# A change to a kernel

A Trainium2 kernel in Tile. Each change is traced through the code before it is run; then its result is given, and at the end why.

## The inputs

From the reference program:

~~~python
D_MODEL = 1024
BATCH = 1
SEQ = 1024
DEPTH = 1
GDN_HEADS = 4
GDN_DK = 128
GDN_DV = 128
GDN_CONV = 4
GDN_CHUNK = 64
NSA_HEADS = 8
NSA_KV_HEADS = 2
NSA_DH = 64
CMP_BLOCK = 32
CMP_STRIDE = 16
CMP_HIDDEN = 256
SEL_BLOCK = 64
SEL_TOPK = 16
SEL_Q_BLOCK = 64
WINDOW = 512
WIN_Q_BLOCK = 128
FORCE_SCORE = 1e9
D_FF = 2816
FFN_CONV = 3
DN_ALPHA = (2 * DEPTH) ** 0.25
DN_BETA = (8 * DEPTH) ** -0.25
LN_EPS = 1e-5
RMS_EPS = 1e-6
GDN_QK = GDN_HEADS * GDN_DK
GDN_VW = GDN_HEADS * GDN_DV
NSA_QW = NSA_HEADS * NSA_DH
NSA_KVW = NSA_KV_HEADS * NSA_DH
IN_SIZES = (GDN_QK, GDN_QK, GDN_VW, GDN_VW, GDN_HEADS, GDN_HEADS,
            NSA_QW, NSA_KVW, NSA_KVW, NSA_KVW, NSA_KVW, NSA_KVW, NSA_KVW, 3 * NSA_HEADS,
            2 * D_MODEL)
D_IN = sum(IN_SIZES)
IN_SPLIT = [int(v) for v in np.cumsum(IN_SIZES)[:-1]]
kernel_name = "hybrid_gdn_nsa_convffn_deepnorm"
~~~

The reference program's inputs, by name, type and shape:

~~~text
x: float32 [1, 1024, 1024]
w_in: float32 [1, 1024, 5408]
gdn_conv_w: float32 [1, 4, 1536]
gdn_a_log: float32 [1, 4]
gdn_dt_bias: float32 [1, 4]
gdn_norm_w: float32 [1, 128]
cmp_pos_k: float32 [1, 32, 64]
cmp_w1_k: float32 [1, 2048, 256]
cmp_w2_k: float32 [1, 256, 64]
cmp_pos_v: float32 [1, 32, 64]
cmp_w1_v: float32 [1, 2048, 256]
cmp_w2_v: float32 [1, 256, 64]
w_branch_gdn: float32 [1, 512, 1024]
w_branch_nsa: float32 [1, 512, 1024]
w_out: float32 [1, 1024, 1024]
ln1_g: float32 [1, 1024]
ln1_b: float32 [1, 1024]
w_up: float32 [1, 1024, 5632]
ffn_conv_w: float32 [1, 3, 5632]
w_down: float32 [1, 2816, 1024]
ln2_g: float32 [1, 1024]
ln2_b: float32 [1, 1024]
~~~

## The kernel

This version passes the check below. Parts that the changes do not touch are left out, as marked.

~~~python
import functools
import math
from contextlib import ExitStack
import concourse.bass as bass
import concourse.tile as tile
from concourse import mybir
from concourse.masks import make_identity
from concourse._compat import with_exitstack
F32 = mybir.dt.float32
F32R = mybir.dt.float32r
BF = mybir.dt.bfloat16
I32 = mybir.dt.int32
AF = mybir.ActivationFunctionType
OP = mybir.AluOpType
AX = mybir.AxisListType
T = 1024
D = 1024
NT = T // 128
KT = D // 128
# ... lines 20 to 26 left out
WO2 = 1
Y0, Y1 = 16, 12
WOS = [4, 5, 6, 7, 8, 9, 10, 11]
# ... lines 30 to 38 left out
        self.fn, self.deps, self.take, self.give = fn, [d for d in deps if d is not None], list(take), list(give)
# ... lines 40 to 43 left out
class Plan:
# ... lines 45 to 49 left out
    def add(self, eng, dur, fn, deps=(), take=(), give=(), seq=False, lat=None, due=None, node=False, grow=(), prio=0):
# ... lines 51 to 71 left out
    def run(self):
# ... lines 73 to 75 left out
        for i, n in enumerate(self.nodes):
# ... lines 77 to 118 left out
HS = (slice(0, 512), slice(512, 1024))
# ... lines 120 to 124 left out
def hybrid_block_kernel(ctx: ExitStack, tc: tile.TileContext, x, w_in, gdn_conv_w, gdn_a_log,
# ... lines 126 to 129 left out
    PE, V, A, G = nc.tensor, nc.vector, nc.scalar, nc.gpsimd
# ... lines 131 to 135 left out
    stream = ctx.enter_context(tc.tile_pool(name="stream", bufs=3))
    small = ctx.enter_context(tc.tile_pool(name="small", bufs=2))
    small.tile([128, 8], F32, name="pad", tag="pad", bufs=1)
    S6 = ctx.enter_context(tc.tile_pool(name="s6", bufs=6))
# ... lines 140 to 142 left out
    dram = ctx.enter_context(tc.tile_pool(name="dram", bufs=1, space=bass.MemoryType.DRAM))
# ... lines 144 to 147 left out
    def wtile():
        return stream.tile([128, 1024], F32, name="w", tag="w")
    def htile(tag):
        return stream.tile([128, 1024], F32R, name=tag, tag=tag)
    def split(w, n=1024):
        wh, wl = htile("wh"), htile("wl")
        A.activation(wh[:, :n], w[:, :n], AF.Copy)
        G.tensor_tensor(wl[:, :n], w[:, :n], wh[:, :n].bitcast(F32), op=OP.subtract)
        return wh, wl
    def load_cols(w, c0, nk, n=128):
        t = wtile()
# ... lines 159 to 168 left out
    for hf in range(2):
        for p in "hl":
            xT[p, hf] = S6.tile([128, KT, 512], F32R, name=f"xT{p}{hf}", tag="s")
# ... lines 172 to 187 left out
    vS = S6.tile([128, NT, 2, 4, 64], F32R, name="vS", tag="s")
# ... lines 189 to 194 left out
    for k0, nk in ((0, 3), (3, 3), (6, 2)):
        w = wtile()
# ... lines 197 to 201 left out
        wh, wl = split(w, nk * 288)
        for k in range(nk):
            vw.append((wh[:, k * 288:(k + 1) * 288], wl[:, k * 288:(k + 1) * 288]))
    for tt in range(2, NT):
        load_x(tt)
    def turn_x(tt):
        ps = big()
        for k in range(KT):
            PE.transpose(ps[:, k * 128:(k + 1) * 128], xi[tt][:, k * 128:(k + 1) * 128], ident)
        psv = ps.rearrange("p (k c) -> p k c", k=KT)
# ... lines 212 to 215 left out
    def v_group(tt):
        hf, o = tt // 4, (tt % 4) * 128
        ps = sm()[:, :288]
        for k in range(KT):
# ... lines 220 to 222 left out
            mm(ps, xl, vw[k][0], False, k == KT - 1)
# ... lines 224 to 268 left out
        ps = sm()
# ... lines 270 to 282 left out
        ps = sm()
# ... lines 284 to 292 left out
    V.tensor_scalar(gates, gates, 0.5, 0.5, op0=OP.mult, op1=OP.add)
    beta = ctile("beta", [NT, 4])
    A.activation(beta, sp[:, :, 24:28], AF.Tanh, scale=0.5)
    V.tensor_scalar(beta, beta, 0.5, 0.5, op0=OP.mult, op1=OP.add)
# ... lines 297 to 306 left out
    V.tensor_scalar(s1, s0, 1.0, None, op0=OP.add)
# ... lines 308 to 310 left out
    V.tensor_tensor(s2, s2, s3, op=OP.mult)
    V.tensor_scalar(s1, s1, 1.0, None, op0=OP.is_equal)
    V.tensor_tensor(s2, s2, s1, op=OP.add)
    V.tensor_tensor(s2, s2, s0, op=OP.mult)
    V.tensor_scalar(av, av, 0.0, None, op0=OP.max)
    V.tensor_tensor(s2, s2, av, op=OP.add)
# ... lines 317 to 324 left out
    ps = sm()
# ... lines 326 to 328 left out
    ps = sm()
# ... lines 330 to 332 left out
    V.tensor_tensor(egd, plv, gc, op=OP.subtract)
# ... lines 334 to 339 left out
    def half(ps, hf):
        return ps[hf] if isinstance(ps, tuple) else ps[:, HS[hf]]
    def chan_gen(ps, ws, xs):
        nk = len(ws)
        for hf in range(2):
            for k in range(nk):
                o = half(ps, hf)
                mm(o, ws[k][0], xs["h", hf][:, k, :], k == 0, False)
                yield
                mm(o, ws[k][0], xs["l", hf][:, k, :], False, False)
                yield
        for hf in range(2):
            for k in range(nk):
                mm(half(ps, hf), ws[k][1], xs["h", hf][:, k, :], False, k == nk - 1)
                yield
    def chan_mm(ps, ws, xs):
        for _ in chan_gen(ps, ws, xs):
            pass
    def ktiles(wh, wl, k0=0, k1=KT):
        return [(wh[:, k * 128:(k + 1) * 128], wl[:, k * 128:(k + 1) * 128]) for k in range(k0, k1)]
    def proj_gen(c0, use, halves=False):
        ws = ktiles(*split(load_cols(w_in, c0, KT)))
        ps = (sm(), sm()) if halves else big()
        yield from chan_gen(ps, ws, xT)
        use(ps)
    xin_cm.close()
    gA = S6.tile([128, 4, T], F32, name="gA", tag="s")
    summed, held = list(range(2 * KD)), []
    wsum = [[dram.tile([128, D], F32, name=f"wsum{r}_{k}") for k in range(KD)] for r in range(2)]
    sig = [dram.tile([128, T], F32, name=f"sig{j}") for j in range(16)]
    gd = tc.tile_pool(name="gdn", bufs=2)
    with gd as gp:
        def th_():
            return gp.tile([128, 512], F32, name="th", tag="th", bufs=3)
        def g5(tag, bufs=2):
# ... lines 375 to 379 left out
        def z_gen(j):
            def use(ps):
                for hs in HS:
# ... lines 383 to 388 left out
        def act_gen(i, h):
            j = 4 * i + h
            def use(ps):
                acc = gp.tile([128, T], F32, name="sil", tag="sil", bufs=4)
                for hs in HS:
# ... lines 394 to 403 left out
        def mix_gen(j):
            def use(ps):
                for hs in HS:
# ... lines 407 to 409 left out
                    nc.sync.dma_start(sig[j][:, hs], th)
            return proj_gen(C_MIX + j * 128, use)
        csl = [slice(c * 128, (c + 1) * 128) for c in range(4)]
        def pre(h, hf, st):
# ... lines 414 to 425 left out
            sq = g5("tmp", 3)
# ... lines 427 to 434 left out
            yield
            gb = g5("tmp", 3)
# ... lines 437 to 440 left out
            dS = g5("tmp", 3)
# ... lines 442 to 445 left out
            dT = g5("tmp", 3)
# ... lines 447 to 450 left out
            eg = g5("tmp", 3)
            A.activation(eg, v4(gr), AF.Exp)
            yield
# ... lines 454 to 490 left out
            yield
# ... lines 492 to 494 left out
            sq = g5("tmp", 3)
# ... lines 496 to 501 left out
            yield
# ... lines 503 to 507 left out
            yield
# ... lines 509 to 515 left out
            kb = g5("tmp", 3)
# ... lines 517 to 519 left out
            yield
            for b in (16, 32, 64):
# ... lines 522 to 526 left out
                yield
# ... lines 528 to 535 left out
                yield
                if b == 32:
# ... lines 538 to 541 left out
                    yield
# ... lines 543 to 548 left out
            yield
        def scan(h, hf, st):
# ... lines 551 to 553 left out
            for c in range(4):
# ... lines 555 to 563 left out
                yield
# ... lines 565 to 578 left out
                yield
            st["S"] = S
            sq = g5("tmp", 3)
# ... lines 582 to 588 left out
            os_ = g5("tmp", 3)
            V.tensor_tensor(os_, v4(o), bc(ms[:, 1]), op=OP.mult)
            yield
            yield
# ... lines 593 to 597 left out
            yield
# ... lines 599 to 604 left out
        with tc.manual_schedule(engines=MS):
# ... lines 606 to 619 left out
            for n, fills in enumerate(plan):
                cur = [e for e in ev if n <= e[0] < n + 1 or (n == 8 and e[0] >= 9)]
                total = 48 * len(fills)
                def chain(fills=fills):
                    for f in fills:
                        yield from f()
# ... lines 626 to 634 left out
    gmask_cm.close()
# ... lines 636 to 638 left out
    cp_cm = ctx.enter_context(ExitStack())
    cp = cp_cm.enter_context(tc.tile_pool(name="cp", bufs=1))
# ... lines 641 to 644 left out
    def q_tile(m, halves=False):
        def use(ps):
            for e in range(2):
                hd = m * 2 + e
                a, b = slice(e * 64, e * 64 + 64), slice(64 - e * 64, 128 - e * 64)
                for hs, p in zip(HS, ps) if halves else ((slice(0, T), ps),):
# ... lines 651 to 665 left out
    def comp_a(kind, st):
        CT = S2b.tile([128, 2, 16, 128], F32R, name=f"C{kind}", tag="s")
        st["C"] = CT
        def use(ps):
            pe = peT[kind]
            for a in range(2):
                C = Cf[:, "kv".index(kind), a, :]
# ... lines 673 to 687 left out
    def comp_b(kind, w1, w2, st):
# ... lines 689 to 692 left out
        for l4 in range(4):
            w = wtile()
            nc.sync.dma_start(w.rearrange("p (k c) -> p k c", k=4),
                              w1[l4 * 512:(l4 + 1) * 512].rearrange("(k p) c -> p k c", p=128))
            wh, wl = split(w)
            for l in range(4):
# ... lines 699 to 701 left out
                yield
                mm(hid, CT[:, 1, ll, :], wh[:, ws], False, False)
                yield
            for l in range(4):
                ll = l4 * 4 + l
                mm(hid, CT[:, 0, ll, :], wl[:, l * 256:(l + 1) * 256], False, ll == 15)
                yield
        t = cp.tile([128, 256], F32, name="ht", tag="c1", bufs=3)
        A.activation(t, hid, AF.Square)
        V.tensor_scalar(t, t, 0.044715, 1.0, op0=OP.mult, op1=OP.add)
        V.tensor_tensor(t, hid, t, op=OP.mult)
        A.activation(t, t, AF.Tanh, scale=math.sqrt(2.0 / math.pi))
        V.scalar_tensor_tensor(t, t, 1.0, hid, op0=OP.add, op1=OP.mult)
        st["t"], st["w2"] = t, w2s
    def comp_c(kind, st):
# ... lines 717 to 722 left out
        for _ in range(CY):
            yield
        o = sm()[:, :128]
        if kind == "k":
            for k in range(2):
                mm(o[:64], w2s[:, k, :], hT[:, k * 128:(k + 1) * 128], k == 0, k == 1)
            A.activation(khc[:64], o[:64], AF.Copy)
            A.activation(khc[64:], o[:64], AF.Copy)
            V.tensor_tensor(klc[:64], o[:64], khc[:64].bitcast(F32), op=OP.subtract)
            V.tensor_copy(klc[64:], klc[:64].bitcast(F32))
        else:
            for g in range(2):
                og = o[:64, g * 64:(g + 1) * 64]
                if g == 1:
                    for _ in range(CY):
                        yield
                for k in range(2):
                    mm(og, hT[:, k * 128 + g * 64:k * 128 + g * 64 + 64], w2s[:, k, :], k == 0, k == 1)
                A.activation(vC[:, g, g, :], og, AF.Copy)
                V.tensor_tensor(vC[:, g, 1 - g, :], og, vC[:, g, g, :].bitcast(F32), op=OP.subtract)
        yield
    def along(main, side, ratio=1):
        for _ in main:
            for _ in range(ratio):
                next(side, None)
        for _ in side:
            pass
    sk, sv = {}, {}
    kS = []
    with tc.manual_schedule(engines=MS):
        comp_a("k", sk)(kc_ps[0])
        B_k = comp_b("k", cmp_w1_k[0], cmp_w2_k[0], sk)
        B_v = comp_b("v", cmp_w1_v[0], cmp_w2_v[0], sv)
        def new_k():
            kS.append(S2b.tile([128, 2, 2, T], F32R, name=f"kS{len(kS)}", tag="s"))
        def new_q():
            qS.append(S2a.tile([128, 4, T], F32R, name="qS1", tag="s"))
        along(q_tile(0), iter(()))
        along(q_tile(1, True), iter(()))
        along(proj_gen(C_VC, comp_a("v", sv)), B_k)
        new_k()
        along(k_tile(0), iter(()))
        new_q()
        along(q_tile(2), B_v)
        new_k()
        along(k_tile(1), comp_c("k", sk))
        along(q_tile(3), comp_c("v", sv))
    am = stream.tile([128, 1024], F32R, name="am", tag="w")
    z0 = wtile()[:, :512]
    V.memset(z0, 0.0)
    dmask, fmask = am[:, 0:128], am[:, 128:256]
    cmask = am[:, 256:768].rearrange("p (t n) -> p t n", t=NT)
    asel(dmask, z0[:, :128], [[-1, 128]], OP.is_ge, -BIG, 0, 1)
    asel(fmask, z0[:, :128], [[1, 128]], OP.is_ge, -BIG, -1, -1)
    asel(cmask, z0.rearrange("p (t n) -> p t n", t=NT), [[128, NT], [-16, 64]], OP.is_ge, -BIG, -31, 1)
    oB = S6.tile([128, 4, T], F32, name="oB", tag="s")
    rot = [0]
    SCALE = "GGGA"
    def scale(p, r):
        e = SCALE[rot[0] % len(SCALE)]
        rot[0] += 1
        if e == "A":
            A.activation(p, p, AF.Copy, scale=r)
        elif e == "V":
            V.tensor_scalar(p, p, r, None, op0=OP.mult)
        else:
            G.tensor_tensor(p, p, r.to_broadcast([128, p.shape[1]]), op=OP.mult)
    def stats(t, g):
        st = small.tile([128, 3, 3, 4], F32, name="st", tag="st", bufs=3)
        return {"t": t, "g": g, "nm": st[:, 0], "su": st[:, 1], "rr": st[:, 2],
                "gt": gates[:, t, g * 12:g * 12 + 12].rearrange("p (r b) -> p b r", b=3)}
    def norm(s, b):
        V.reciprocal(s["rr"][:, b], s["su"][:, b])
        V.tensor_tensor(s["rr"][:, b], s["rr"][:, b], s["gt"][:, b], op=OP.mult)
    def score_steps(s, b):
        t, g = s["t"], s["g"]
        tq = slice(t * 128, t * 128 + 128)
        lo = max(0, t - 4) if b else 0
        n = (t + 1 - lo) * 128
        if t:
# ... lines 803 to 809 stand in the diff
        def heads(r0):
            ps = big()
            pv = ps.rearrange("p (m c) -> p m c", m=m)[:, :, :n]
            for i in range(m):
                q = qS[g][:, r0 + i, tq]
                for c0 in range(0, n, 512):
                    c1 = min(n, c0 + 512)
                    ks = slice(lo * 128 + c0, lo * 128 + c1)
                    mm(pv[:, i, c0:c1], q, kS[b][:, g, 0, ks], True, False)
                    mm(pv[:, i, c0:c1], q, kS[b][:, g, 1, ks], False, c1 < n and not (b and c0 == 0 and t >= 4))
                if b and t >= 4:
                    mm(pv[:, i, 0:128], identr, fmask, False, True)
                mm(pv[:, i, n - 128:n], identr, dmask, False, True)
            rs = slice(r0, r0 + m)
            nm, su = s["nm"][:, b + 1, rs], s["su"][:, b + 1, rs]
            V.reduce_max(nm, pv if m > 1 else pv[:, 0], axis=AX.X, negate=True)
            for i in range(m):
                A.activation(P[:, r0 + i, :n], pv[:, i], AF.Exp, bias=nm[:, i:i + 1], accum_out=su[:, i:i + 1])
        def fin():
            norm(s, b + 1)
            rr = s["rr"][:, b + 1]
            for r in range(4):
                scale(P[:, r, :n], rr[:, r:r + 1])
        return [lambda r0=r0: heads(r0) for r0 in range(0, 4, m)] + [fin]
    def cmp_scores(s):
        t, g = s["t"], s["g"]
        tq = slice(t * 128, t * 128 + 128)
        csv = sm()[:, :256].rearrange("p (r n) -> p r n", r=4)
        mm(csv, identr, cmask[:, t:t + 1, :].to_broadcast([128, 4, 64]), True, False)
        for r in range(4):
            mm(csv[:, r], qS[g][:, r, tq], khc[:, g * 64:g * 64 + 64], False, False)
            mm(csv[:, r], qS[g][:, r, tq], klc[:, g * 64:g * 64 + 64], False, r == 3)
        nm = s["nm"][:, 0]
        V.reduce_max(nm, csv, axis=AX.X, negate=True)
        V.tensor_scalar(nm, nm, 1e29, None, op0=OP.min)
        Pc = cp.tile([128, 4, 64], F32, name="Pc", tag="c1", bufs=3)
        V.tensor_tensor(Pc, csv, nm[:, :, None].to_broadcast([128, 4, 64]), op=OP.add)
        A.activation(Pc, Pc, AF.Exp)
        V.reduce_sum(s["su"][:, 0], Pc, axis=AX.X)
        V.tensor_scalar(s["su"][:, 0], s["su"][:, 0], 1e-30, None, op0=OP.max)
        norm(s, 0)
        G.tensor_tensor(Pc, Pc, s["rr"][:, 0, :, None].to_broadcast([128, 4, 64]), op=OP.mult)
        s["c"] = Pc
    def pv_pairs(s):
        t, g = s["t"], s["g"]
        todo = []
        for b in range(2):
            P, lo = s[b]
            for j in range(lo, t + 1):
                todo.append((P, (j - lo) * 128, 128, vS[:, j, b, 2 * g:2 * g + 2, :].rearrange("p s d -> p (s d)")))
            if b == 0:
                todo.append((s["c"], 0, 64, vC[:, g].rearrange("p s d -> p (s d)")))
# ... lines 862 to 868 stand in the diff
        def prod(i, vv, ph, pl):
            if i == 0:
                s["o"] = sm()
            mm(s["o"], vv, ph, i == 0, False)
            mm(s["o"], vv, pl, False, i == len(todo) - 1)
            if i == len(todo) - 1:
                fin()
        def pair(i0):
            tps = []
            for P, c0, n, _ in todo[i0:i0 + 2]:
                tp = sm()
                for r in range(4):
                    PE.transpose(tp[:n, r * 128:(r + 1) * 128], P[:, r, c0:c0 + n], ident)
                tps.append(tp)
            flush()
            for i, (tp, (_, _, n, vv)) in enumerate(zip(tps, todo[i0:i0 + 2])):
                x = htile(("wh", "wl")[i])
                ph, pl = x[:n, :512], x[:n, 512:]
                A.activation(ph, tp[:n], AF.Copy)
                V.tensor_tensor(pl, tp[:n], ph.bitcast(F32), op=OP.subtract)
                pend.append(functools.partial(prod, i0 + i, vv, ph, pl))
        return [functools.partial(pair, i) for i in range(0, len(todo), 2)], (t + 3) // 2
    def flush():
        while pend:
            pend.pop(0)()
    def weave(a, b):
        na, nb = len(a), len(b)
        ib = 0
        for i, f in enumerate(a):
            f()
            while ib < nb and ib * na < (i + 1) * nb:
                b[ib]()
                ib += 1
        for f in b[ib:]:
            f()
    def down_sums():
        if held:
            b, k, cs = held.pop()
            for o, x, y in ((0, 1, 0), (1, 3, 1), (3, 3, 0), (2, 2, 3)):
                G.tensor_tensor(b[:, o], b[:, x], b[:, y], op=OP.subtract)
            for r in range(2):
                nc.sync.dma_start(wsum[r][k].rearrange("p (h c) -> p h c", h=2)[:, :, cs], b[:, 2 * r:2 * r + 2, :])
        if summed:
            k, c = divmod(summed.pop(0), 2)
            cs = slice(c * 256, c * 256 + 256)
            b = wtile().rearrange("p (b c) -> p b c", b=4)
            for r in range(2):
                src = w_down[(k + KD * r) * 128:(k + KD * r + 1) * 128, :].rearrange("p (h c) -> p h c", h=2)
                nc.sync.dma_start(b[:, 2 * r:2 * r + 2, :], src[:, :, cs])
            held.append((b, k, cs))
    pend = []
    pairs, n0 = [], 0
    oT, wab, sg = {}, {}, {}
    def split_high(src, nm_, pool, engines):
        hi = oT[nm_, "hi"] = pool.tile([128, 4, T], F32R, name=f"o{nm_}h", tag="s")
        for hf, hs in enumerate(HS):
            oT[nm_, "h", hf] = hi[:, :, hs]
            for k in range(4):
                if engines[k % len(engines)] is V:
                    V.tensor_copy(hi[:, k, hs], src[:, k, hs])
                else:
                    A.activation(hi[:, k, hs], src[:, k, hs], AF.Copy)
    def split_low(src, nm_, pool, engine):
        hi = oT[nm_, "hi"]
        lo = pool.tile([128, 4, T], F32R, name=f"o{nm_}l", tag="s")
        for hf, hs in enumerate(HS):
            oT[nm_, "l", hf] = lo[:, :, hs]
            for k in range(4):
                engine.tensor_tensor(lo[:, k, hs], src[:, k, hs], hi[:, k, hs].bitcast(F32), op=OP.subtract)
    def load_ab(j, get):
        jc = slice(j * 128, j * 128 + 128)
        wh, wl = htile("wh"), htile("wl")
        full = get() if get is wtile else None
        for i in range(2):
            w = full[:, HS[i]] if full is not None else get()
            wv = w.rearrange("p (k c) -> p k c", c=128)
            if i == 0:
                nc.sync.dma_start(wv, w_a.rearrange("(k p) c -> p k c", p=128)[:, :, jc])
            else:
                for g in range(2):
                    nc.sync.dma_start(wv[g * 64:g * 64 + 64],
                                      w_b[g * 256:(g + 1) * 256, jc].rearrange("(r d) c -> d r c", d=64))
            A.activation(wh[:, HS[i]], w, AF.Copy)
            G.tensor_tensor(wl[:, HS[i]], w, wh[:, HS[i]].bitcast(F32), op=OP.subtract)
        wab[j] = wh, wl
    with tc.manual_schedule(engines=MS):
        for t, g in UNITS:
            s = stats(t, g)
            down_sums()
            if (t, g) == (0, 0):
                split_high(gA, "A", S6, [A, V])
            if (t, g) == (0, 1):
                load_ab(0, wtile)
                split_low(gA, "A", S6, G)
            weave(score_steps(s, 0), pairs[:n0])
            cmp_scores(s)
            if t > 2:
                down_sums()
            weave(score_steps(s, 1), pairs[n0:])
            pairs, n0 = pv_pairs(s)
        def branch(j, i):
            ps = big()
# ... lines 971 to 984 stand in the diff
                        mh = mT["h", hf][:, j, :]
                        A.activation(mh, a[:, HS[hf]], AF.Copy)
                        (V if j >= KT - 2 else G).tensor_tensor(mT["l", hf][:, j, :], a[:, HS[hf]],
                                                                mh.bitcast(F32), op=OP.subtract)
            if last:
                for hf in range(2):
                    for k in range(4):
                        o = ps[:, HS[hf]]
                        mm(o, ws[k][0], xs["h", hf][:, k, :], k == 0, False)
                        mm(o, ws[k][0], xs["l", hf][:, k, :], False, False)
# ... lines 995 to 1001 stand in the diff
                            mm(ps[:, HS[hf]], ws[k][p], xs[q, hf][:, k, :], (p, q, k) == (0, "h", 0),
                               (p, q, k) == (0, "l", 3))
                            yield
                use(slice(0, T))
            else:
                yield from chan_gen(ps, ws, xs)
                use(slice(0, T))
        def fill():
# ... lines 1010 to 1020 stand in the diff
        split_high(oB, "B", S2b, [A, V])
# ... lines 1022 to 1032 stand in the diff
        def load_out(nh, k, w):
            if k == 0:
                wo[nh] = [(S2a, S2b)[nh].tile([128, KT, 512], F32R, name=f"wo{p}{nh}", tag="s") for p in "hl"]
            n = w.shape[1] // 512
            ks = slice(k, k + n)
            wv = w.rearrange("p (k c) -> p k c", k=n)
            nc.sync.dma_start(wv, w_out.rearrange("(k p) c -> p k c", p=128)[:, ks, HS[nh]])
            A.activation(wo[nh][0][:, ks, :], wv, AF.Copy)
# ... lines 1041 to 1052 stand in the diff
    ps_cm.close()
    psq = ctx.enter_context(tc.tile_pool(name="psq", bufs=8, space=bass.MemoryType.PSUM, reuse_waits="tile"))
    def pq():
        return psq.tile([128, 512], F32, name="pq", tag="pq")
    hres = [dram.tile([128, D], F32, name=f"hres{tt}") for tt in range(NT)]
    gdr = {(b, k): dram.tile([128, 512 if b in "AB4" else T], F32, name=f"gdr{b}{k}") for b in "ABSC4" for k in range(KD)}
    hS = [S6.tile([128, 4, D], F32, name=f"h{i}", tag="s") for i in range(2)]
    for tt in range(NT):
        nc.sync.dma_start(hS[tt // 4][:, tt % 4, :], x2[tt * 128:(tt + 1) * 128, :])
    l1g = row_bcast(ln1_g, D, "l1g", stream, "wh")
    l1b = row_bcast(ln1_b, D, "l1b", stream, "wl")
    V.tensor_scalar(fcw[:, :, NFF:], fcw[:, :, NFF:], 0.5, None, op0=OP.mult)
    XB = {}
    def hrow(tt):
        return hS[tt // 4][:, tt % 4, :]
    def merge(ps, tt, nh):
        hf, o = tt // 4, (tt % 4) * 128
        who, wlo = wo[nh]
        for k in range(KT):
            mh, ml = mT["h", hf][:, k, o:o + 128], mT["l", hf][:, k, o:o + 128]
            mm(ps, mh, who[:, k, :], k == 0, False)
            mm(ps, mh, wlo[:, k, :], False, False)
            mm(ps, ml, who[:, k, :], False, k == KT - 1)
    def residual(ps, tt, nh):
        o = hrow(tt)[:, HS[nh]]
        V.scalar_tensor_tensor(o, o, ALPHA, ps, op0=OP.mult, op1=OP.add)
    with tc.manual_schedule(engines=MS):
        for tt in range(NT):
            ps = pq()
            merge(ps, tt, 0)
            residual(ps, tt, 0)
        for k in range(0, KT, 2):
            load_out(1, k, wtile())
    for n, (q, hf) in {1: ("h", 0), 2: ("l", 0), 6: ("h", 1), 7: ("l", 1)}.items():
        XB[n] = mT[q, hf].rearrange("p (i k) c -> p i k c", i=2)
    for n in (3, 5):
        XB[n] = S2a.tile([128, 2, 4, 512], F32R, name=f"xb{n}", tag="s")
    tp_cm = ctx.enter_context(ExitStack())
    tp = tp_cm.enter_context(tc.tile_pool(name="tp", bufs=3, side="right"))
    def xpart(n, i, tt):
        return XB[n][:, i, :, (tt % 4) * 128:(tt % 4) * 128 + 128]
    def copy(o, i):
        A.activation(o, i, AF.Copy)
    def ln_stats(h):
        bs = small.tile([128, 2, 6], F32, name="bs", tag="bs")
        for i, hs in enumerate(HS):
            V.bn_stats(bs[:, i, :], h[:, hs])
        ag = small.tile([128, 6], F32, name="ag", tag="ag", bufs=4)
        V.bn_aggr(ag[:, 0:2], bs)
        V.tensor_scalar(ag[:, 2:3], ag[:, 1:2], 1e-5, None, op0=OP.add)
        return ag
    def ln_pow(ag):
        rsqrt(ag[:, 3:4], ag[:, 2:3], 1)
    def ln_shift(ag):
        V.scalar_tensor_tensor(ag[:, 4:5], ag[:, 0:1], -1.0, ag[:, 3:4], op0=OP.mult, op1=OP.mult)
    def ln_norm(o, h, ag):
        A.activation(o, h, AF.Identity, scale=ag[:, 3:4], bias=ag[:, 4:5])
    P = Plan({"G": G, "V": V})
    P.pool("bank", 8)
    P.pool("ring", tokens=["wh", "wl", "wh", "wl"])
    P.pool("raw", tokens=["w", "w", "w"])
    P.pool("tmp", 3)
    P.pool("ag", 4)
    P.pool("u", 0)
    P.pool("sum", 0)
    P.pool("acc0", 0)
    P.pool("acc1", 0)
    P.pool("slot", 0)
    state = {}
    ORDER = (0, 4, 1, 5, 2, 3, 6, 7)
    AHEAD = 4
    merged, normed, stored, turned = {}, {}, {}, {}
    def rows(tt):
        s = state[tt] = {}
        h = hrow(tt)
        def m(_):
            s["ps"] = pq()
            merge(s["ps"], tt, 1)
        def st(_):
            residual(s["ps"], tt, 1)
            s["ag"] = ln_stats(h)
        prev = merged[ORDER[ORDER.index(tt) - 1]] if tt != ORDER[0] else None
# ... lines 1135 to 1139 left out
        if tt < 4:
            z = P.add("A", 1.15, lambda _: ln_norm(h, h, s["ag"]), [w], give=[(n, "ag")])
            for hs in HS:
                a = P.add("G", 1.25, lambda _, hs=hs: G.tensor_tensor(h[:, hs], h[:, hs], l1g[:, hs], op=OP.mult), [z])
                outs.append(P.add("G", 1.25, lambda _, hs=hs: G.tensor_tensor(h[:, hs], h[:, hs], l1b[:, hs], op=OP.add), [a]))
        else:
            zs = []
            for i, hs in enumerate(HS):
# ... lines 1148 to 1160 left out
        def t_(_):
            s["t"] = ps = [pq(), pq()]
            for k in range(KT):
# ... lines 1164 to 1175 left out
    def turn_first(tt):
        s = state[tt]
        for i, n in enumerate((1, 2)):
# ... lines 1179 to 1181 left out
    def turn_second(tt):
        s = state[tt]
        add = functools.partial(P.add, prio=-12)
        p12, p22 = (lambda: s["p"][0]), (lambda: s["p"][1])
        def tmp():
            return tp.tile([128, 512], F32, name="tb", tag="tb").rearrange("p (k c) -> p k c", k=4)
        def a1(_):
            s["t3"] = tmp()
            copy(s["t3"], p12())
        def a3(_):
            s["t4"] = tmp()
# ... lines 1193 to 1196 left out
        A1 = add("A", .5, a1, [t], take=["tmp"])
# ... lines 1198 to 1202 left out
        A3 = add("A", .5, a3, [D12], take=["tmp"])
        H5 = add("A", .5, hi(5, tt, p12), [D12])
        D3 = add("V", .6, lambda _: V.tensor_tensor(t3(), p22(), t3(), op=OP.subtract), [A1])
        L3 = add("V", .6, lo(3, tt, p22), [H3])
        H7 = add("A", .53, hi(7, tt, t3), [D3])
        L7 = add({"G": 1.25, "V": .65}, None, lo(7, tt, t3), [H7], give=[(A1, "tmp")])
        D5 = add("V", .6, lambda _: V.tensor_tensor(p22(), p22(), t4(), op=OP.subtract), [A3, L3, D3])
        H6 = add("A", .5, hi(6, tt, p22), [D5])
        D6 = add("V", .6, lambda _: V.tensor_tensor(t4(), p22(), xpart(2, 0, tt).bitcast(F32), op=OP.subtract),
                   [D5, f2])
# ... lines 1213 to 1216 left out
        def h4(_):
            if 4 not in XB:
                XB[4] = S6.tile([128, 2, 4, 512], F32R, name="xb4", tag="s")
            hi(4, tt, t4)(_)
        H4 = add("A", .53, h4, [G2] + [stored[i] for i in range(4)] + [turned[i] for i in range(4)])
        L4 = add({"G": 1.25, "V": .65}, None, lo(4, tt, t4), [H4], give=[(A3, "tmp")])
# ... lines 1223 to 1229 left out
    def wide(_):
        S2b_cm.close()
# ... lines 1232 to 1234 left out
    P.add("X", 0, lambda _: None, [normed[t][i] for t in range(NT) for i in range(2)], lat=0,
          grow=[("ring", ["wh", "wl"])])
    P.add("X", 0, lambda _: state.__setitem__("accs", S6.tile([128, 4, T], F32, name="accs", tag="s")),
# ... lines 1238 to 1240 left out
    def load_raw(c0, due):
        def f(node):
            t = node.tile = wtile() if node.tok["raw"] == "w" else ff().tile([128, 1024], F32, name="wx", tag="wx", bufs=1)
# ... lines 1244 to 1248 left out
    def make(f, n, src, deps, give=()):
        fast = {"G": 1.25, "V": .65} if FORD.index(f) < 3 else "G"
        def h_(node):
            tag = node.tok["ring"]
            p = ff() if tag == "ws" else stream
# ... lines 1254 to 1279 left out
    class Group:
        def __init__(self, i, f):
            self.i, self.f, self.n, self.t = i, f, {}, {}
        def weights(self, part):
            f = self.f
            if part == 0:
                w1 = load_raw(f * 128, 0)
                A11, A12 = (lambda: w1.tile[:, HS[0]]), (lambda: w1.tile[:, HS[1]])
# ... lines 1288 to 1295 left out
            A11, A12 = (lambda: w1.tile[:, HS[0]]), (lambda: w1.tile[:, HS[1]])
            A21, A22 = (lambda: w2.tile[:, HS[0]]), (lambda: w2.tile[:, HS[1]])
# ... lines 1298 to 1306 left out
            self.s2 = P.add(e, 1.25, s2, [self.s1] + wait, take=["tmp"], node=True)
# ... lines 1308 to 1312 left out
            s4 = P.add(e, 1.25, lambda e: e.tensor_tensor(A11(), A12(), self.s2.tile, op=OP.subtract),
                       [W[f, 2][1], s3, W[f, 6][1]], give=[(self.s2, "tmp")])
# ... lines 1315 to 1331 left out
        def after(self, n):
# ... lines 1333 to 1342 left out
            def scaled(i, bank, h, j, deps, take=()):
                return P.add("A", .58, lambda _: A.activation(acc(i)[:, HS[h]], t[bank], AF.Copy,
# ... lines 1345 to 1355 left out
            elif n == 6:
                u_("u2", lambda: V.tensor_tensor(t["u2"], t["b"], t["u1"], op=OP.add), "V", .6, [p, N["u1"]],
                   [(N["u1"], "u")])
            elif n == 7:
                u_("u3", lambda: V.tensor_tensor(t["u3"], t["c"], t["u2"], op=OP.add), "V", .6, [p, N["u2"]])
            elif n == 5:
                N["c22"] = P.add("V", .6, lambda _: V.tensor_tensor(t["c"], t["d"], t["u3"], op=OP.add), [p, N["u3"]])
                N["s1c"] = None
            elif n == 2:
                pass
            elif n == 4:
# ... lines 1367 to 1369 left out
                c21 = P.add("V", .6, lambda _: V.tensor_tensor(t["b"], t["u3"], t["b"], op=OP.subtract), [p, N["u3"]],
                            give=[(N["u3"], "u")])
# ... lines 1372 to 1375 left out
            else:
                c12 = P.add("V", .6, lambda _: V.tensor_tensor(t["d"], t["d"], t["u2"], op=OP.add), [p, N["u2"]],
                            give=[(N["u2"], "u")])
# ... lines 1379 to 1382 left out
                for h, bank in enumerate("ad"):
                    z = P.add("A", .5, lambda _, h=h, bank=bank: A.activation(t[bank], acc(0)[:, HS[h]], AF.Tanh, scale=0.5),
                              [x, N["ta"]])
                    def g_(_, h=h, bank=bank):
                        V.scalar_tensor_tensor(t[bank], t[bank], 1.0, acc(0)[:, HS[h]], op0=OP.add, op1=OP.mult)
                        V.tensor_tensor(acc(0)[:, HS[h]], t[bank], acc(1)[:, HS[h]], op=OP.mult)
# ... lines 1389 to 1393 left out
    def pair(a, c):
        k = a.f
        block = lambda i, h: state["accs"][:, i, HS[h]]
# ... lines 1397 to 1406 left out
        da = store("A", 0, HS[0], a.out)
        dc = store("C", 2, slice(0, T), c.out)
        db, ds, d4 = store("B", 0, HS[1], [s3]), store("S", 1, slice(0, T), [s2]), store("4", 3, HS[0], [s4])
        a.n["free"] = P.add("X", 0, lambda _: None, [da, db, ds, s4], lat=0, give=[(a.n["sa"], "acc0")])
        c.n["end"] = P.add("X", 0, lambda _: None, [dc, d4], lat=0, give=[(c.n["sa"], "acc1")])
    groups = [Group(i, f) for i, f in enumerate(FORD)]
    for g in groups[:AHEAD]:
        g.weights(0)
    for f, g in enumerate(groups):
# ... lines 1416 to 1422 left out
    for f, g in enumerate(groups):
# ... lines 1424 to 1452 left out
    def first_u(_):
        state["du"] = S6.tile([128, 2, 4, 512], F32, name="du", tag="s")
        state["ln"] = ff().tile([128, NT, 64], F32, name="sb", tag="sb", bufs=1)
    kept = P.add("X", 0, first_u, [chain["sum"], final.n[5], W[final.f, 5][1]], take=["slot", "sum"], lat=0)
    gam = [load_l2(ln2_g, hs) for hs in HS]
    bet = [load_l2(ln2_b, hs) for hs in HS]
    def operands(n, k):
        b, ah, r, up, wh_ = SRC[n]
        def load(node):
            tag = node.tok["raw"]
            t = node.tile = (ff() if tag in ("wx", "ws") else stream).tile([128, 1024], F32, name=tag, tag=tag,
                                                                           bufs={"wx": 1, "ws": 4}.get(tag, 3))
            nc.sync.dma_start(t[:, :512], gdr[b, k][:, HS[ah]])
            src = w_down[(k + KD * up) * 128:(k + KD * up + 1) * 128, :] if r is None else wsum[r][k]
            nc.sync.dma_start(t[:, 512:], src[:, HS[wh_]])
        L = DN["load"] = P.add("S", 1.9, load, [gstore[b, k], DN.get("load", chain["load"])], take=["raw"], lat=0, node=True)
        land = P.add("X", 0, lambda _: None, [L], lat=2.0)
        def high(node):
            if k % 2 == 0:
                DN[n, "t", k // 2] = S6.tile([128, 2, 2, D], F32R, name="wd", tag="s")
# ... lines 1473 to 1514 left out
    def vop(d, fn, deps, give=()):
        return P.add("V", d, fn, deps, give=list(give), due=(4.0,) if give else None)
    def addrow(t, h, src, scale, deps, give=()):
        def f(_):
            o = hrest(t)[:, HS[h]]
# ... lines 1520 to 1526 left out
    def half_stats(t, h, deps):
        return vop(.62, lambda _: V.bn_stats(lns(t)[:, 6 * h:6 * h + 6], hrest(t)[:, HS[h]]), deps)
    def finish_row(t, deps):
# ... lines 1530 to 1537 left out
        for h, hs in enumerate(HS):
# ... lines 1539 to 1545 left out
            y = P.add("V" if (t, h) == (3, 1) else "G", 1.25, lambda e, h=h, hs=hs: e.tensor_tensor(
                hrest(t)[:, hs], hrest(t)[:, hs], l2[2 + h], op=OP.add), [y, bet[h]])
# ... lines 1548 to 1572 left out
    for t, e in enumerate(down(3, c22, 7)):
# ... lines 1574 to 1576 left out
    cut = next(i for i, n in enumerate(order) if n is opened)
# ... lines 1578 to 1587 left out
def kernel(**inputs):
# ... lines 1589 to 1591 left out
    from concourse import mybir as _mybir
    from concourse.bass_utils import run_bass_kernel_spmd as _run
# ... lines 1594 to 1599 left out
    for i, (shape, dtype) in enumerate(_OUTS):
# ... lines 1601 to 1606 left out
~~~

## The check

Each version is built for the chip and then run in the instruction-level simulator with its race detector on. The run must end, and the outputs must be finite and agree with the reference within bounds. A version can fail by a data race, a semaphore race, a deadlock, NaN or inf, wrong values, a read of memory that it has not written, or a refusal by the build. The simulator fills memory that was never written with NaN and refuses most reads of bytes that still belong to an earlier tile. Tile gives a tile its slot at its first write; tiles of one tag take their slots in the order in which the code first writes them, while other ready work may be reordered; a deadlock over slots is found when the kernel is built.

## Change 1, to the kernel above

~~~diff
--- before.py
+++ after.py
@@ -803,7 +803,7 @@
             P = S6.tile([128, 4, T], F32, name=f"P{b}", tag="s")
         else:
             if b == 0:
-                s["P"] = stream.tile([128, 2, 4, 128], F32, name="Pw", tag="wl")
+                s["P"] = (S6 if g else stream).tile([128, 2 + g, 4, 128], F32, name="Pw", tag="s" if g else "wl")
             P = s["P"][:, b]
         s[b] = (P, lo)
         m = 4 if n <= 256 else 2 if n <= 512 else 1
@@ -862,7 +862,7 @@
         def fin():
             o = s["o"]
             m, e = slice(g * 64, g * 64 + 64), slice(64 - g * 64, 128 - g * 64)
-            tmp = wtile()[m, :512]
+            tmp = s["P"].rearrange("p b r c -> p b (r c)")[m, 2, :] if (t, g) == (0, 1) else wtile()[m, :512]
             A.activation(tmp, o[e], AF.Copy)
             V.tensor_tensor(oB[m, :, t * 128:t * 128 + 128], o[m].rearrange("p (r q) -> p r q", r=4),
                             tmp.rearrange("p (r q) -> p r q", r=4), op=OP.add)
@@ -971,14 +971,25 @@
             ws = ktiles(*wab[j], i * 4, i * 4 + 4)
             xs = {(p, hf): oT["AB"[i], p, hf] for p in "hl" for hf in range(2)}
             last = (i, j) == (1, KT - 1)
-            t = wtile()
-            nc.sync.dma_start(t, sig[i * 8 + j])
-            sg[i, j] = t
+            if (j, i) == (0, 1):
+                parts = [cg.tile([128, 512], F32, name="wab", tag="wab") for _ in HS]
+            else:
+                t = wtile()
+                parts = [t[:, hs] for hs in HS]
+                sg[i, j] = t
+            for p, hs in zip(parts, HS):
+                nc.sync.dma_start(p, sig[i * 8 + j][:, hs])
             def use(hs):
-                V.tensor_tensor(t[:, hs], ps[:, hs], t[:, hs], op=OP.mult)
+                if (j, i) == (0, 1):
+                    for p, h in zip(parts, HS):
+                        V.tensor_tensor(p, ps[:, h], p, op=OP.mult)
+                        V.tensor_tensor(sg[0, j][:, h], sg[0, j][:, h], p, op=OP.add)
+                else:
+                    V.tensor_tensor(t[:, hs], ps[:, hs], t[:, hs], op=OP.mult)
                 if i == 1:
                     a = sg[0, j]
-                    V.tensor_tensor(a[:, hs], a[:, hs], t[:, hs], op=OP.add)
+                    if j:
+                        V.tensor_tensor(a[:, hs], a[:, hs], t[:, hs], op=OP.add)
                     for hf in range(2):
                         if HS[hf].start < hs.start or HS[hf].stop > hs.stop:
                             continue
@@ -995,7 +1006,7 @@
                         mm(o, ws[k][1], xs["h", hf][:, k, :], False, k == 3)
                         yield
                     use(HS[hf])
-            elif (i, j) == (0, 0):
+            elif j == 0:
                 for p, q in ((0, "h"), (1, "h"), (0, "l")):
                     for hf in range(2):
                         for k in range(4):
@@ -1010,11 +1021,13 @@
             yield from branch(0, 0)
             load_ab(1, wtile)
             yield from branch(1, 0)
+            yield from branch(2, 0)
         y0 = fill()
         for p in pairs:
             for _ in range(Y0):
                 next(y0, None)
             p()
+        load_ab(2, wtile)
         for _ in range(Y1):
             next(y0, None)
         flush()
@@ -1022,11 +1035,11 @@
         split_low(oB, "B", S2b, V)
         for _ in y0:
             pass
-        cp_cm.close()
         mT = {}
         for hf in range(2):
             for p in "hl":
                 mT[p, hf] = S6.tile([128, KT, 512], F32R, name=f"mT{p}{hf}", tag="s")
+        cp_cm.close()
         cg_cm = ctx.enter_context(ExitStack())
         cg = cg_cm.enter_context(tc.tile_pool(name="cg", bufs=CGB))
         wo = {}
@@ -1041,12 +1054,12 @@
             G.tensor_tensor(wo[nh][1][:, ks, :], wv, wo[nh][0][:, ks, :].bitcast(F32), op=OP.subtract)
         def cgt():
             return cg.tile([128, 512], F32, name="wab", tag="wab")
-        for n, (j, i) in enumerate([(0, 1), (1, 1)] + [(j, i) for j in range(2, KT) for i in range(2)]):
+        for n, (j, i) in enumerate([(0, 1), (1, 1), (2, 1)] + [(j, i) for j in range(3, KT) for i in range(2)]):
             if i == 0:
                 load_ab(j, cgt)
-            if n + 1 in WOS:
+            if n + 2 in WOS:
                 for e in range(WO2):
-                    load_out(0, WOS.index(n + 1) * WO2 + e, cgt())
+                    load_out(0, WOS.index(n + 2) * WO2 + e, cgt())
             for _ in branch(j, i):
                 pass
         cg_cm.close()
~~~

### Trace

1. Hunks in order.
 - Score tile: for t = 0, g = 1, `Pw` becomes `[128, 3, 4, 128]` F32 (6 KiB) in S6, tag "s", instead of stream tag "wl".
 - `fin` of unit (0, 1): `tmp` is row 2 of that `Pw` instead of a "w" tile.
 - `branch`: for (0, 1) the sig data goes to two cg "wab" tiles. Elsewhere it stays in one "w" tile, now loaded by two half DMAs. `use` is changed to match.
 - The split matmul order applies to `j == 0`, so to (0, 1) as well.
 - `fill` also runs `branch(2, 0)`, with `load_ab(2, wtile)` placed after the pairs.
 - `cp_cm.close()` moves below the mT `tile()` calls.
 - The final list drops (2, 0), and the WOS test uses `n + 2`.

2. S6 slots at unit (0, 1). Does a seventh "s" tile appear? The pool has 6 slots. xT is finished with its projections. The UNITS list is left out, but `fill` starting on wab[0], loaded in unit (0, 1), and 16·2 + 12 = 44 steps against 48 in the old `fill` fit (0, 1) as the last unit, whose `todo` has 3 entries and 2 pairs. Live then are vS, gA, oB, oAh, oAl and Pw: six. The P0 and P1 of the unit before (0, 0) are transposed out by the pairs woven into (0, 0), so their two slots serve oAl and Pw. If the (0, g) units came first instead, oB would be unwritten until a `fin`, and gA would go free after `split_low`; the count holds there too.

3. The four mT tiles. Slots needed: four, with oAh and oAl still live. vS ends at the last `prod`, gA at `split_low(gA...)`, Pw at `fin`, and oB at `split_low(oB...)`. All four come before `branch(0, 1)` calls `use`, the first writer of mT. The space is enough.

4. `tmp` shape and contents. `s["P"].rearrange("p b r c -> p b (r c)")[m, 2, :]` gives 64 partitions (64..127) × 512 F32. A writes it from `o[e]` (partitions 0..63), and V then reads exactly those bytes. Rows 0 and 1 hold the probabilities, so nothing overlaps, and the other half of row 2 is never read. The key "P" is set whenever t is 0, and the third row exists because `2 + g` is 3. The operands are PSUM to SBUF on ScalarE, then a VectorE add with one PSUM input; the Trainium skill's PSUM page allows at most one such tensor input. The two SBUF partition ranges in that add both start at 64.

5. "wh" ring, 3 slots. First writes run: wab0, the two x tiles of unit (0, 0), x0 (pair 0), wab1, x2 (pair 1), wab2. x2 takes x0's slot after `flush()` inside pair 1. Then `load_ab(2, wtile)` needs a fourth "wh" while wab0, wab1 and x2 are live. x2 is read by its `prod`, and that `prod` is issued only by the `flush()` after the Y1 loop. Is this a deadlock?
 - The first `A.activation(wh...)` of load_ab(2) waits. PE must reach `prod(2)`.
 - Before it, PE has the 12 Y1 steps, total steps 33 to 44. `branch(1, 0)` began at step 25, so these are its steps 9 to 20.
 - Steps 9 to 16 read wh of wab1, and 17 to 20 read its wl; load_ab(1) filled both on A and G ahead of load_ab(2).
 - x2's `ph` and `pl` were written on A and V in pair 1, before load_ab(2).
 - So PE reaches `prod(2)` without help from the waiting activation, and x2 is released. `fin`'s A copy comes after load_ab(2) in the code, but x2's release does not need it.

 No cycle.

6. "wl" ring. First writes run: wab0, the x1 of unit (0, 0), x1 (pair 0), wab1, wab2. x1 is consumed by the `flush()` in pair 1, before load_ab(2). The old code had Pw here as well, which made load_ab(1) wait; moving it to S6 removes that. The three long-lived wl tiles are wab0..2, which fit.

7. "w" ring, 3 slots. After the scores, `am` goes free. First writes run: load_ab(0) data, the `tmp` of fin(7, 1), sg00 (first `next(y0)`), the `tmp` of fin(0, 0) in pair 0, load_ab(1) data, sg01, load_ab(2) data, sg02. sg00 and sg01 persist; load_ab(2) data takes the third slot once load_ab(1) data and `tmp` are consumed; sg02 takes it next. Now sg00, sg01 and sg02 fill the ring. Would `branch(0, 1)` need a fourth? No, its parts are cg tiles. Its `use` consumes sg00, whose release admits the tile of (1, 1); that branch then releases its own tile for (2, 1), and after it sg01. A `tmp` for fin(0, 1) between load_ab(2) and sg02 is avoided by step 4.
 - Down-sum tiles: KD is left out. With D_FF / 256 = 11 there are 22 items, and 16 units give 16 + 10 = 26 calls if UNITS has every pair, enough to drain `held`.

8. `fill` timing. `branch(2, 0)` reads `wab[2]` only after step 48. The generator stands at 44 when Y1 ends, so load_ab(2) ran first. The remaining 28 steps go in `for _ in y0`. From `branch(2, 0)` on, each new `big()` waits on V's `use` of an older one. V's use of (0, 0) is issued early, and its use of (1, 0) follows `split_low(oB...)`, which depends on `fin`, already issued. No cycle on PSUM.

9. `branch(0, 1)` arithmetic. Parts are multiplied by `ps[:, h]` and added into `sg[0, j][:, h]` in both halves; `if j:` skips the second add, so the sum is formed once. The name `t` is unassigned for (0, 1), but `use` touches it only under `else` or `if j:`. `p` and `h` in `use` are loop locals, so the outer matmul loop's `p` does not leak in. `cg` is bound before this generator body runs. In other branches `parts` are slices of `t`, both written before `use`.

10. Matmul order for (0, 1). Passes (wh, h), (wl, h), (wh, l) cover both halves and 4 k values; start is at (0, "h", 0) and stop at (0, "l", 3) for each half. Each half opens once with its own 512-column bank, as the Trainium skill's PSUM page requires of a first matmul. The same three products are summed as in `chan_gen`.

11. cg. Both parts can be live at once, if two slots are free; CGB is left out. Each is 2 KiB in an unchanged pool. They come first in that ring, and later tiles reuse them after `use`. The moved `cp_cm.close()` still precedes the cg pool, and mT gets addresses only at first write, so the move changes no overlap.

12. Final loop. There are 3 + 10 = 13 entries, n = 0..12. `n + 2` in 4..11 gives n = 2..9, eight calls with k = 0..7, so wo[0] is complete. The first comes at (2, 1), as before. load_ab(3) at n = 3 takes the slot of wab0, dead since (0, 1).

13. Weighing. The riskiest access is wab2's first write into "wh" while x2 awaits its product; it is closed by the `flush()` after the Y1 loop, which PE reaches on data already written. Slots in S6 and "w" come out exactly full, not over. What remains uncertain is CGB and UNITS, which are left out. The forecast is that the version passes.

Verdict before the run: it passes the check (chance of passing: 84 in 100).

### Result

The version passed the check.

## Why change 1 passed

A near version deadlocked:

~~~text
DeadlockException: Deadlock detected!
Tile wh_8554 (needed by I-8555, InstActivation from kernel.py::887) is waiting for a slot of tag 'wh' (without tag= or offset=, a tile's tag is its name) of pool 'stream' (bufs=3); all of that tag's slots are held by wh_8338, wh_8512, wh_8522.
Tile wab_8751 (needed by I-8752, InstDMACopy from kernel.py::949) is waiting for a slot of tag 'wab' (without tag= or offset=, a tile's tag is its name) of pool 'cg' (bufs=3); all of that tag's slots are held by wab_8635, wab_8636, wab_8747.
If the tiles on a line above must be live at the same time, raise bufs= for their tag or give some of them another tag.
[cut]
~~~

From that version to this one:

~~~diff
--- before.py
+++ after.py
@@ -804,5 +804,5 @@
         else:
             if b == 0:
-                s["P"] = (S6 if g else stream).tile([128, 2, 4, 128], F32, name="Pw", tag="s" if g else "wl")
+                s["P"] = (S6 if g else stream).tile([128, 2 + g, 4, 128], F32, name="Pw", tag="s" if g else "wl")
             P = s["P"][:, b]
         s[b] = (P, lo)
@@ -863,5 +863,5 @@
             o = s["o"]
             m, e = slice(g * 64, g * 64 + 64), slice(64 - g * 64, 128 - g * 64)
-            tmp = wtile()[m, :512]
+            tmp = s["P"].rearrange("p b r c -> p b (r c)")[m, 2, :] if (t, g) == (0, 1) else wtile()[m, :512]
             A.activation(tmp, o[e], AF.Copy)
             V.tensor_tensor(oB[m, :, t * 128:t * 128 + 128], o[m].rearrange("p (r q) -> p r q", r=4),
@@ -1021,5 +1021,4 @@
             yield from branch(0, 0)
             load_ab(1, wtile)
-            load_ab(2, wtile)
             yield from branch(1, 0)
             yield from branch(2, 0)
@@ -1029,4 +1028,5 @@
                 next(y0, None)
             p()
+        load_ab(2, wtile)
         for _ in range(Y1):
             next(y0, None)
~~~

The deciding place is the three-slot "wh" ring around the last unit's second `pair`. `branch(0, 0)` has 24 steps, so `load_ab(1, wtile)` runs in the second round of Y0 = 16, before that `p()`. The ring then holds wab[0], x of the first pair and wab[1].

In the near version `load_ab(2, wtile)` stood next to it, so wab[2] took the slot that the `flush()` inside the pair frees. The pair's own `htile("wh")` then had no slot: the message has wh_8554, needed by an activation that counts to `A.activation(ph, tp[:n], AF.Copy)`, with all three slots held (wab[0], wab[1], wab[2], by count). wab[0] is last read in `branch(0, 1)`, which needs `split_high(oB, ...)`, hence `fin`, hence the product of the tile that waits: a cycle. The "wab" line in cg is likely a consequence, two of its holders being the parts of `branch(0, 1)`.

With `load_ab(2, wtile)` after the pairs, x of the second pair is written first, and wab[2] waits for it. The `flush()` after Y1 releases it, and the 12 steps before that read only wab[1] and older data. The rule, from the text of the check and the message: one tag's tiles take slots at first write in code order, and a tile waits while all slots are held.

On a chip. No chip run of this version is shown, and a pass in the simulator leaves that open.

The trace in hindsight. The forecast was right. Step 5 decided it: it found the fourth "wh" tile, asked about a deadlock, and closed it with the `flush()` after Y1, recounting steps 33 to 44 correctly as steps 9 to 20 of `branch(1, 0)`. Step 2 rests on a guess at UNITS, which is left out, and step 7 on guesses at KD and UNITS; the pass settles the slot doubts for the simulator and the build. Step 11 left CGB open; the near version's message gives cg bufs=3, enough for the two parts.

To carry over. When a prefetch that fills a ring is moved across a consumer using the same tag, list first writes in code order. Check that no short-lived tile queues behind tiles whose last reader depends on that tile's result.
